# A change to a kernel

A Trainium2 kernel in raw Bass. Each change is traced through the code before it is run; then its result is given, and at the end why.

## The inputs

From the reference program:

~~~python
D_MODEL = 2048
BATCH = 1
SEQ = 256
DEPTH = 2
CHUNK = 64
N_MIXERS = 3
EPS = 1e-6
DA_HEAD_DIM = 128
DA_HEADS = D_MODEL // (2 * DA_HEAD_DIM)
DA_VALUE_DIM = 2 * DA_HEAD_DIM
Q_BLOCK = 128
S5_GROUP = 16
S5_GROUPS = D_MODEL // S5_GROUP
S5_STATE = 64
S5_DT_MIN = 0.001
S5_DT_MAX = 0.1
RET_QK_DIM = 256
RET_HEADS = D_MODEL // RET_QK_DIM
RET_V_DIM = 2 * RET_QK_DIM
ROPE_BASE = 10000.0
D_FF = 4 * D_MODEL
N_A = (DEPTH + N_MIXERS - 1) // N_MIXERS
N_B = (DEPTH + N_MIXERS - 2) // N_MIXERS
N_C = DEPTH // N_MIXERS
F32 = jnp.float32
DEPTH_2 = 1
FOX_HEAD_DIM = 128
FOX_WIDTH = D_MODEL // 2
FOX_HEADS = FOX_WIDTH // FOX_HEAD_DIM
RWKV_HEAD_DIM = 64
RWKV_WIDTH = D_MODEL // 2
RWKV_HEADS = RWKV_WIDTH // RWKV_HEAD_DIM
DECAY_LORA = max(32, int(round(D_MODEL ** 0.5 * 1.8 / 32)) * 32)
AAA_LORA = max(32, int(round(D_MODEL ** 0.5 * 1.8 / 32)) * 32)
RMS_EPS = 1e-6
GN_EPS = 64e-5
L2_EPS = 1e-12
FOX_COLS = sum(FOX_SIZES)
RWKV_COLS = sum(RWKV_SIZES)
def setup_inputs(seed=0):
    out = dict(first_inputs(seed))
    for name, value in second_inputs(seed + 1).items():
        if name != "x":
            out[name + "_2"] = value
    return out
def setup_inputs(seed=0):
    import zlib
    import numpy as np
    out = dict(_drawn_inputs(seed))
    spreads = {}
    factors = {'a_subln': 3.411,
     'b_a_re': 64.0,
     'b_a_im': 30.12,
     'b_log_dt': 36.576,
     'b_b_re': 41.192,
     'b_b_im': 44.288,
     'b_c_re': 42.984,
     'b_c_im': 45.912,
     'fox_forget_bias_2': 21.92,
     'rwkv_w2_2': 4.965,
     'rwkv_a0_2': 5.784,
     'rwkv_r_k_2': 3.746,
     'rwkv_ln_w_2': 4.389,
     'rwkv_ln_b_2': 8.0}
    for name, (base, spread) in spreads.items():
        noise = np.random.default_rng([zlib.crc32(name.encode()), seed]).standard_normal(out[name].shape)
        drawn = base * np.exp(spread * noise) if base else spread * noise
        out[name] = __import__('jax').numpy.asarray(drawn.astype(out[name].dtype))
    for name, factor in factors.items():
        out[name] = (out[name] * factor).astype(out[name].dtype)
    return out
~~~

## The kernel

This version passes the check below. Parts that the changes do not touch are left out, as marked.

~~~python
import math
from contextlib import ExitStack
import concourse.bass as bass
from concourse import mybir
F32 = mybir.dt.float32
F32R = mybir.dt.float32r
ALU = mybir.AluOpType
ACT = mybir.ActivationFunctionType
AX = mybir.AxisListType.X
P = 128
S = 256
MT = S // P
D = 2048
KT = D // P
NW = 512
UK = 2
# ... lines 17 to 32 left out
H1 = D // 2
# ... lines 34 to 37 left out
R_HD = 64
R_HEADS = H1 // R_HD
R_PAIRS = R_HEADS // 2
# ... lines 41 to 45 left out
TC = 64
LEVELS = 5
# ... lines 48 to 78 left out
    def mark(self, sem, ins, *name):
        self.passed += 1
        assert self.value[name] == self.passed, (name, self.passed, self.value[name])
        ins.then_inc(sem, 1)
# ... lines 83 to 125 left out
def rwkv_steps():
    pe, act, dve = [], [], [("one",)]
    for m in range(MT):
        pe += [("lin", m), ("cum", m), ("tot", m)] + [("T", m, i) for i in range(8)]
        act += [("decay",)] * (m == 0) + [("sqrt", m), ("sigw", m), ("sgH", m), ("siga", m)]
        act += [("sz", i) for i in range(MT)] * (m == 0)
        act += [("E2", m), ("E1", m), ("E0", m), ("E3", m), ("lam", m)] + [("T", m, i) for i in range(8)]
        dve += [("kk0", m), ("kk2", m), ("kks", m), ("kkm", m), ("kkr", m), ("kk", m), ("sgL", m)]
        dve += [("ka", m), ("k'", m), ("b", m), ("sum", m, 0), ("sum", m, 1), ("bo0", m), ("bo1", m), ("bon", m)]
        dve += [("kkh", m), ("rh", m), ("bh", m), ("kh", m), ("bt", m), ("kt", m)]
        dve += [("zz", i) for i in range(MT)] * (m == 0)
# ... lines 137 to 144 stand in the diff
            pe += [("Q", m, lv, k) for k in range(2)] + [("XQ", m, lv, k) for k in range(2)]
            dve += [("Q", m, lv, k) for k in range(2)]
            for k in range(2):
                dve += ([("X", m, lv, k)] if lv < LEVELS else []) + [("XT", m, lv, k)]
        if m:
            dve += ends[0]
        pe += [("U", m), ("W", m), ("M", m), ("R", m), ("N", m), ("Y", m), ("S", m, 0), ("O", m, 0), ("S", m, 1), ("O", m, 1)]
# ... lines 152 to 187 left out
def build(nc, I, out):
    with ExitStack() as ctx:
        def sb(name, shape, dt=F32):
            return ctx.enter_context(nc.sbuf_tensor(name, shape, dt))
        def sem(name):
            return ctx.enter_context(nc.semaphore(name))
# ... lines 194 to 198 left out
        def at(region, offset_kib, name, shape, dt=F32):
            base, size = regions[region]
            nbytes = 4 * math.prod(shape[1:])
            assert offset_kib * 1024 + nbytes <= size, (name, offset_kib, nbytes, size)
            return nc.alloc_sbuf_tensor_at(name, shape, dt, offset=base + int(offset_kib * 1024))
        X = sb("X", [P, MT, D])
# ... lines 205 to 250 left out
        eye = at("gain", 5.25, "eye", [P, S5_C])
# ... lines 252 to 285 left out
        kkrT = [at("mix", 16 * m, f"kkrT{m}", [P, R_PAIRS, 2, P]) for m in range(MT)]
        bkT = [at("mix", 16 * m + 8, f"bkT{m}", [P, R_PAIRS, 2, P]) for m in range(MT)]
# ... lines 288 to 295 left out
        kkh = [at("mix", 32, "kkh0", [P, H1]), at("hid", 0, "kkh1", [P, H1])]
# ... lines 297 to 299 left out
        A4 = [at("xt", 8 + 16 * e, f"A4{e}", [P, 8, 4, TC]) for e in range(2)]
        XA = at("stg", 0, "XA", [P, R_HEADS, TC])
        XT = at("stg", 4, "XT", [P, R_HEADS, TC])
        QQ = at("mix", 40, "QQ", [P, R_HEADS, TC])
        AV = at("mix", 44, "AV", [P, R_HEADS, R_HD])
        nU = at("stg", 0, "nU", [P, H1])
        nW = at("mix", 40, "nW", [P, H1])
# ... lines 307 to 312 stand in the diff
        prev = at("gain", 0, "prev", [P, MT, NW])
        lo = at("gain", 4, "lo", [P, MT, LC])
        lmu = at("gain", 5.75, "lmu", [P, 2 * LORA])
        fbias = at("gain", 6.5, "fbias", [P, F_HEADS])
        lf = at("gain", 6.75, "lf", [P, 3, MT, F_HEADS])
        gg = at("mix", 0, "gg", [P, 2, 2, MT, NW])
# ... lines 319 to 321 left out
        rsm = sb("rsm", [P, 10, R_HEADS])
        lamT = sb("lamT", [P, MT, R_PAIRS, 2])
# ... lines 324 to 326 left out
        eye64 = sb("eye64", [P, TC])
# ... lines 328 to 333 left out
        level = sb("level", [P, LEVELS + 2, P])
# ... lines 335 to 342 left out
        RPE, RACT, RDVE = Steps(rpe_names), Steps(ract_names), Steps(rdve_names)
        srs = sb("srs", [P, 3, S5_PAIRS])
        g_dram = nc.dram_tensor("g_scratch", (P, S5_L, S5_C, 2, S5_P), F32, kind="Internal").ap()
        f_dram = nc.dram_tensor("f_scratch", (2, P, S5_HP, 2, S5_L * S5_C), F32, kind="Internal").ap()
        k_dram = nc.dram_tensor("k_scratch", (2, 8, P, S5_L * S5_C), F32, kind="Internal").ap()
        r_dram = nc.dram_tensor("r_scratch", (P, S5_PAIRS, 2, S5_N), F32, kind="Internal").ap()
# ... lines 349 to 374 left out
        acc = [[ctx.enter_context(nc.psum_tensor(f"acc{a}{m}", [P, NW], F32)) for m in range(MT)] for a in range(2)]
        tp = [ctx.enter_context(nc.psum_tensor(f"tp{b}", [P, 2, S], F32)) for b in range(2)]
        wk = [ctx.enter_context(nc.psum_tensor(f"wk{b}", [P, 2, S], F32)) for b in range(2)]
# ... lines 378 to 392 left out
        x2_done = sem("x2_done")
        xn_done = sem("xn_done")
        group_done = sem("group_done")
        group_high = sem("group_high")
        group_free = sem("group_free")
        relu_done = sem("relu_done")
# ... lines 399 to 404 stand in the diff
        d_pe, d_act, d_dve = sem("d_pe"), sem("d_act"), sem("d_dve")
        out_done = sem("out_done")
        s5_in = sem("s5_in")
        s5_act = sem("s5_act")
        s5_step = sem("s5_step")
        s5_pool = sem("s5_pool")
# ... lines 411 to 436 left out
        gate_out = [sem("gate_out0"), sem("gate_out1")]
# ... lines 438 to 442 left out
        r_ln_in = sem("r_ln_in")
        r_pe, r_act, r_dve = sem("r_pe"), sem("r_act"), sem("r_dve")
# ... lines 445 to 455 left out
        def _(sp):
            t = Tally()
            def load(c, j, src):
                sp.wait_ge(split_done, c * UNITS + (j + 1))
                sp.dma_start(raw[:, j % RAW], src).then_inc(raw_in[j % RAW], 16)
# ... lines 461 to 467 left out
            def stream_mlp(w1, w2):
# ... lines 469 to 471 left out
                with sp.Fori(0, FB) as b:
# ... lines 473 to 475 left out
                    for c in range(4):
                        for j in range(UNITS):
                            rows = w2[bass.ds(b * D + j * UK * P, UK * P), c * NW:(c + 1) * NW]
                            load(b * 8 + (c0 + 4 + c), j, rows.rearrange("(k p) n -> p k n", p=P))
                t.chunk += 8 * FB
            def load_g(b):
                n = b % 3
                src = g_dram.rearrange("(h q e g) s c r p -> h (g s c) q e (r p)", h=2, e=2, g=2)
                for h in range(2):
                    sp.dma_start(gt[:, n, 2 * h:2 * h + 2].rearrange("p e r s -> p e (r s)"), src[h, :, b]).then_inc(gt_in[n], 16)
            def load_r(b):
                n = b % 4
                src = r_dram.rearrange("p (h q e) c s -> p h q (e c s)", h=2, e=2)[:, :, b]
                sp.dma_start(rt[:, n].rearrange("p (h e) c s -> p h (e c s)", h=2), src).then_inc(rt_in[n], 16)
            def load_f(b):
                n = b % 3
                src = f_dram.rearrange("h p (q e) r s -> p h q (e r s)", e=2)[:, :, b]
                sp.dma_start(ft[:, n].rearrange("p (h e) r s -> p h (e r s)", h=2), src).then_inc(ft_in[n], 16)
# ... lines 494 to 518 left out
            for q in range(QT):
                cols = slice(q * NW, (q + 1) * NW)
                sp.dma_start(X[:, :, cols], I["x"][0].rearrange("(m p) n -> p m n", p=P)[:, :, cols]).then_inc(x_in[q], 16)
# ... lines 522 to 543 left out
            for j in range(UNITS):
                rows = w[j * UK * P:(j + 1) * UK * P]
                sp.wait_ge(split_done, c0 * UNITS + j + 1)
                sp.dma_start(raw[:, j % RAW, :, 0:F_HEADS],
                             rows[:, 4 * H1:4 * H1 + F_HEADS].rearrange("(k p) n -> p k n", p=P)).then_inc(raw_in[j % RAW], 16)
                sp.dma_start(raw[:, j % RAW, :, F_HEADS:LC],
                             rows[:, 8 * H1 + F_HEADS:8 * H1 + LC].rearrange("(k p) n -> p k n", p=P)).then_inc(raw_in[j % RAW], 16)
# ... lines 551 to 570 left out
        def _(pool):
# ... lines 572 to 631 left out
            def s5_tables():
# ... lines 633 to 731 left out
                for i in range(S5_PAIRS // 8):
# ... lines 733 to 744 left out
                    rows = slice(64 * g + 16 * e, 64 * g + 16 * e + 16)
                    src = k_dram.rearrange("h q (a g c) n -> g c (h q a) n", a=4, g=2)[g][:, :, 0:(S5_L - e) * S5_C]
                    pool.dma_start(Tt[rows, :, e * S5_C:], src).then_inc(toep_in, 16)
                    if i == 5:
                        pool.dma_start(gain[:], norms[2].broadcast_to([P, D])).then_inc(gain_in, 16)
                for b in range(2):
                    pool.wait_ge(phases_out[b], 16 * 4)
                for q in range(QT):
                    h, cols = q // 2, slice((q % 2) * NW, (q % 2 + 1) * NW)
                    for m in range(MT):
                        pool.wait_ge(xn_done, MT * (QT * 2 + q) + m + 1)
                        rows = slice(64 * h + 32 * m, 64 * h + 32 * m + 32)
                        for e in range(S5_L):
                            pool.dma_start(U2[rows, e, cols], xn[e:P:S5_L, m, q * NW:(q + 1) * NW]).then_inc(u_in[q], 16)
# ... lines 759 to 773 left out
            def previous_tokens():
                for n in range(8):
# ... lines 776 to 780 left out
                    if n:
                        pool.dma_start(mixmu[:], I["rwkv_shift_mix_2"][:, n * NW:(n + 1) * NW].broadcast_to([P, NW])).then_inc(mixmu_in, 16)
            def delta_parameters():
                def bcast(name, dst, s):
                    pool.dma_start(dst, I[name].broadcast_to([P, H1])).then_inc(s, 16)
                pool.wait_ge(f_dve, FDVE["og", 1])
                for m in range(MT):
                    for v, (low, bias) in enumerate((("rwkv_w2_2", "rwkv_w0_2"), ("rwkv_a2_2", "rwkv_a0_2"))):
# ... lines 789 to 791 left out
                        pool.wait_ge(shift_out, 17)
                        bcast("rwkv_k_k_2", par[:], r_par_in)
                for m in range(MT):
                    if m:
                        pool.wait_ge(r_dve, RDVE["kt", m - 1])
                        bcast("rwkv_k_k_2", par[:], r_par_in)
                    pool.wait_ge(r_dve, RDVE["kk0", m])
                    bcast("rwkv_k_a_2", par[:], r_par_in)
                    pool.wait_ge(r_dve, RDVE["ka", m])
                    pool.dma_start(par[:], I["rwkv_r_k_2"].rearrange("o h n -> o (h n)").broadcast_to([P, H1])).then_inc(r_par_in, 16)
                pool.wait_ge(r_pe, RPE["L", 0])
                bcast("rwkv_ln_w_2", lnw[:], r_ln_in)
                bcast("rwkv_ln_b_2", lnb[:], r_ln_in)
            for n, g in enumerate(norms):
                if n:
                    pool.wait_ge(xn_done, MT * QT * n)
                if n == 5:
                    pool.wait_ge(mix_done, 2)
                if n == 2:
                    s5_tables()
                if n and n != 2:
                    pool.dma_start(gain[:], g.broadcast_to([P, D])).then_inc(gain_in, 16)
                if n == 4:
                    pool.dma_start(gain2[:], I["norm_gain_2"][0:1].broadcast_to([P, D])).then_inc(gain_in, 16)
# ... lines 816 to 823 left out
        def _(pe):
            t = Tally()
            def product(c, fill, par, aH, aL, mid=None, first=None, n=NW, between=None, slots=SLOTS):
                pe.wait_ge(acc_free, fill * 2 + 2)
                for j in range(UNITS):
# ... lines 829 to 835 left out
                    for u in range(UK):
                        k = j * UK + u
                        for m in range(MT):
                            rows, bank = slice(m * P, m * P + P), acc[par][m][:, 0:n]
# ... lines 840 to 842 left out
                    for u in range(UK):
                        k = j * UK + u
                        for m in range(MT):
                            rows, bank = slice(m * P, m * P + P), acc[par][m][:, 0:n]
# ... lines 847 to 1116 left out
            def first_unit(j):
# ... lines 1118 to 1121 left out
                for u in range(UK):
                    k = GLU_FIRST[j] * UK + u
                    for m in range(MT):
                        rows = slice(m * P, m * P + P)
# ... lines 1126 to 1128 left out
                for u in range(UK):
                    k = GLU_FIRST[j] * UK + u
                    for m in range(MT):
                        rows = slice(m * P, m * P + P)
# ... lines 1133 to 1236 left out
            C = [tp[0], tp[1], wk[0], wk[1]]
            C = [b[:].rearrange("p a s -> p (a s)") for b in C]
            B = [acc[0][0], acc[0][1], acc[1][0], acc[1][1]]
            B = [b[:] for b in B] + C
            def wait(name_act=None, name_dve=None):
                if name_act:
                    pe.wait_ge(r_act, RACT[name_act])
                if name_dve:
                    pe.wait_ge(r_dve, RDVE[name_dve])
            def prep_lin(m):
                pe.wait_ge(r_low_in[m], 64)
                wait(name_dve=("one",))
                if m:
                    wait(("T", m - 1, 7))
# ... lines 1251 to 1257 left out
            def prep_cum(m):
                wait(name_dve=("sgL", m))
                wait(("siga", m))
# ... lines 1261 to 1267 left out
            def prep_tot(m):
                wait(("E3", m))
# ... lines 1270 to 1272 left out
            def prep_turn(m, part):
                wait(("T", m, 3) if part else ("E3", m))
                pairs = ((kkh[m][:], "kkh"), (rr[:, m], "rh")) if part else ((E1[m][:], "bh"), (E2[m][:], "kh"))
                for i, (src, name) in enumerate(pairs):
                    wait(name_dve=(name, m))
                    for q in range(2):
                        if not part and i and q:
                            wait(("lam", m))
# ... lines 1281 to 1305 left out
            pe.wait_ge(r_act, RACT["T", 1, 7])
# ... lines 1307 to 1309 left out
            half = [slice(0, TC), slice(TC, P)]
            quads = [(a, b) for a in range(2) for b in range(2)]
            heads = sorted(range(R_HEADS), key=lambda h: (h % 8, h))
            nat = lambda h: 2 * (h % 8) + h // 8
            head = lambda h: slice(nat(h) * R_HD, (nat(h) + 1) * R_HD)
            for m in range(MT):
                for j in range(4):
                    if m:
                        if j == 2:
                            wait(("Y", m - 1, 1))
                        wait(name_dve=("O", m - 1, 1) if j == 3 else ("S", m - 1, 1))
# ... lines 1321 to 1325 left out
                    for pp in range(2):
                        for v in range(2):
                            for e, c in quads:
                                p = 2 * j + pp
                                o = B[b0 + e][half[c], (2 * pp + v) * P:(2 * pp + v + 1) * P]
                                last = nc.tensor.matmul(o, bkT[m][half[e], p, v, half[c]], kkrT[m][half[e], p, :, half[c]],
                                                        start=True, stop=True)
                    RPE.mark(r_pe, last, "A", m, j)
                wait(name_dve=("A", m, 0, 1))
                for p in range(R_PAIRS):
                    for e, c in quads:
# ... lines 1337 to 1346 stand in the diff
                    for k in range(2):
# ... lines 1348 to 1354 stand in the diff
                        wait(name_dve=("Q", m, lv, k))
                        for h in range(8 * k, 8 * k + 8):
# ... lines 1357 to 1373 stand in the diff
                    for c, e in quads:
                        cols = slice(p * P + 64 * e, p * P + 64 * e + 64)
                        last = nc.tensor.matmul(B[c][half[e], p * TC:(p + 1) * TC], nU[half[c], cols], bt[m][half[c], cols],
                                                start=True, stop=True)
                RPE.mark(r_pe, last, "M", m)
                for p in range(R_PAIRS):
                    for c, e in quads:
                        cols = slice(p * P + 64 * e, p * P + 64 * e + 64)
                        last = nc.tensor.matmul(B[4 + c][half[e], p * TC:(p + 1) * TC], nU[half[c], cols], A4[e][half[c], p, 1],
                                                start=True, stop=True)
                RPE.mark(r_pe, last, "R", m)
                wait(("W", m, 1))
                for p in range(R_PAIRS):
                    for c, e in quads:
                        cols = slice(p * P + 64 * e, p * P + 64 * e + 64)
                        nc.tensor.matmul(B[2 + c][half[e], p * TC:(p + 1) * TC], kr[half[c], m, cols], vr[half[c], m, cols],
                                         start=True, stop=False)
                    for c, e in quads:
                        cols = slice(p * P + 64 * e, p * P + 64 * e + 64)
                        last = nc.tensor.matmul(B[2 + c][half[e], p * TC:(p + 1) * TC], bt[m][half[c], cols], nW[half[c], cols],
# ... lines 1394 to 1404 left out
                for c in range(2):
                    if c == 0:
                        wait(("M", m, 1))
                        if m:
                            wait(name_dve=("S", m - 1, 1))
                    else:
                        wait(name_dve=("S", m, 0))
# ... lines 1412 to 1416 left out
                    wait(name_dve=("R", m, 1))
# ... lines 1418 to 1429 left out
            for c in range(4):
                for j in range(UNITS):
# ... lines 1432 to 1444 left out
                    for u in range(UK):
                        k = j * UK + u
                        for m in range(MT):
                            rows, bank = slice(m * P, m * P + P), acc[par][m][:]
# ... lines 1449 to 1451 left out
                    for u in range(UK):
                        k = j * UK + u
                        for m in range(MT):
                            rows, bank = slice(m * P, m * P + P), acc[par][m][:]
# ... lines 1456 to 1467 left out
            def last_high(j, m):
                for u in range(UK):
                    k, rows = j * UK + u, slice(m * P, m * P + P)
                    nc.tensor.matmul(acc[1][m][:], hH[:, k, rows], wH[:, j % SPLIT, u], start=k == 0, stop=False)
                    nc.tensor.matmul(acc[1][m][:], hL[:, k, rows], wH[:, j % SPLIT, u], start=False, stop=False)
            def last_low(j, m):
                for u in range(UK):
                    k, rows = j * UK + u, slice(m * P, m * P + P)
# ... lines 1476 to 1495 left out
        def _(act):
            t = Tally()
            def split(c, half, small=False, units=None):
                for j in units or range(half * HALF, half * HALF + HALF):
# ... lines 1500 to 1503 left out
                    nc.scalar.copy(wH[:, j % SPLIT, :, 0:n], raw[:, j % RAW, :, 0:n]).then_inc(high_done, 1)
# ... lines 1505 to 1548 left out
            def high(n, nh, bank, dst):
                act.wait_ge(group_done, n + 1)
                nc.scalar.copy(dst, tp[bank][:]).then_inc(group_high, 1)
# ... lines 1552 to 1637 left out
            act.dma_start(lamv[:], I["a_lambda"].rearrange("o a d -> o (a d)").broadcast_to([P, 4 * DA_HD])).then_inc(lam_in, 16)
# ... lines 1639 to 1766 left out
            nc.scalar.copy(rs4, tp[0][:, 0, 0:S5_L]).then_inc(rs_in, 1)
# ... lines 1768 to 1857 left out
            act.dma_start(mixmu[:], I["rwkv_shift_mix_2"][:, 0:NW].broadcast_to([P, NW])).then_inc(f_in, 16)
            act.dma_start(lmu[:], I["rwkv_shift_mix_2"][:, 4 * H1:].broadcast_to([P, 2 * LORA])).then_inc(f_in, 16)
            act.dma_start(fbias[:], I["fox_forget_bias_2"].broadcast_to([P, F_HEADS])).then_inc(f_in, 16)
# ... lines 1861 to 1875 left out
            def second_turned(c):
                if c < 4:
                    for g in range(2):
# ... lines 1879 to 1881 left out
                        nc.scalar.copy(dst[:, k:k + 2], tp[g][:]).then_inc(group_free, 1)
# ... lines 1883 to 1886 left out
            def second_out(c):
# ... lines 1888 to 1890 left out
                for m in range(MT):
                    r = rboth[:, m:m + 1]
                    src = acc[c % 2][m][:]
# ... lines 1894 to 1899 left out
                    if m == 0:
# ... lines 1901 to 1904 left out
                        if c >= 19:
                            act.wait_ge(gate_out[c % 2], 16 * ((c - 19) // 2 + 1))
                    if c == 4:
                        FACT.mark(f_act, nc.scalar.activation(lo[:, m], src[:, 0:LC], ACT.Copy, scale=r), "lo", m)
                    elif c > 16:
                        nc.scalar.activation(dst, src, ACT.Sigmoid, scale=r).then_inc(acc_free, 1)
                    else:
                        nc.scalar.activation(dst, src, ACT.Copy, scale=r).then_inc(acc_free, 1)
                if c > 16:
                    n = c - 17
                    act.wait_ge(acc_free, 2 * (f0 + 16 + n) + 6)
                    act.dma_start(gates[n // 4][:, :, (n % 4) * NW:(n % 4 + 1) * NW], stg[:, c % 2]).then_inc(gate_out[c % 2], 16)
# ... lines 1917 to 1947 left out
            C = [tp[0], tp[1], wk[0], wk[1]]
            C = [b[:].rearrange("p a s -> p (a s)") for b in C]
            B = [acc[0][0], acc[0][1], acc[1][0], acc[1][1]]
            B = [b[:] for b in B] + C
# ... lines 1952 to 1955 left out
            def prep_slot(p):
# ... lines 1957 to 1965 left out
                if s == 1:
                    act.wait_ge(r_dve, RDVE["kks", m])
                    RACT.mark(r_act, nc.scalar.activation(rsm[:, 1], rsm[:, 0], ACT.Sqrt), "sqrt", m)
                    act.wait_ge(r_pe, RPE["lin", m])
# ... lines 1970 to 1973 left out
                    act.wait_ge(r_act, RACT["sigw", m])
# ... lines 1975 to 1977 left out
                if s == 3:
                    act.wait_ge(r_dve, RDVE["sum", m, 1])
                    RACT.mark(r_act, nc.scalar.activation(E2[m][:], E1[m][:], ACT.Exp, scale=-NEG_DECAY), "E2", m)
                    RACT.mark(r_act, nc.scalar.activation(E1[m][:], E1[m][:], ACT.Exp, scale=NEG_DECAY), "E1", m)
# ... lines 1982 to 1984 left out
                if s == 6:
                    act.wait_ge(r_pe, RPE["tot", m])
                    RACT.mark(r_act, nc.scalar.activation(lamT[:, m].rearrange("p a c -> p (a c)"), C[3][:, 0:2 * R_PAIRS], ACT.Exp), "lam", m)
                if s in (7, 9):
                    if s == 7:
                        act.wait_ge(r_dve, RDVE["bt", m])
                    for i in range(2 * s - 14, 2 * s - 10):
                        dst = (bkT if i < 4 else kkrT)[m][:, 4 * (i % 2):4 * (i % 2) + 4, (i // 2) % 2]
                        act.wait_ge(r_pe, RPE["T", m, i])
                        RACT.mark(r_act, nc.scalar.copy(dst, C[i % 4].rearrange("p (a t) -> p a t", a=4)), "T", m, i)
            slot_chunks(prep_slot, lambda k: second_out(17 + k))
            t.fill += 24
            def high_half(k0):
                for g in range(4):
                    high(t.group + g, None, g % 2, xH[:, k0 + 2 * g:k0 + 2 * g + 2])
                t.group += 4
            high_half(0)
# ... lines 2002 to 2011 stand in the diff
                        RACT.mark(r_act, nc.scalar.mul(dst[:, q * NW:(q + 1) * NW], B[b0 + q], -1.0), name, m, q)
                if m:
                    end(m - 1)
                act.wait_ge(r_pe, RPE["M", m])
                for c in range(2):
                    RACT.mark(r_act, nc.scalar.copy(MM[:, c].rearrange("p a s -> p (a s)"), B[c]), "M", m, c)
                act.wait_ge(r_pe, RPE["Y", m])
                for q in range(2):
                    RACT.mark(r_act, nc.scalar.copy(yy[m][:, q * NW:(q + 1) * NW], B[6 + q]), "Y", m, q)
            for b in range(2):
                act.wait_ge(gate_out[b], 64)
# ... lines 2023 to 2069 left out
        def _(dve):
            t = Tally()
            def split(c, half, small=False, units=None):
                for j in units or range(half * HALF, half * HALF + HALF):
                    dve.wait_ge(high_done, c * UNITS + (j + 1))
                    n = LC if small else NW
                    nc.vector.tensor_tensor(wL[:, j % SPLIT, :, 0:n], raw[:, j % RAW, :, 0:n],
                                            wH[:, j % SPLIT, :, 0:n].bitcast(F32), ALU.subtract).then_inc(split_done, 1)
# ... lines 2078 to 2120 left out
            def low(nh, bank, dH, dL):
                dve.wait_ge(group_high, nh + 1)
                nc.vector.tensor_tensor(dL, tp[bank][:], dH.bitcast(F32), ALU.subtract).then_inc(group_free, 1)
# ... lines 2124 to 2135 left out
            def lead_gain(q, g=gain, fill=None, glu=None):
                cols = slice(q * NW, (q + 1) * NW)
                for m in range(MT):
# ... lines 2139 to 2142 left out
                    nc.vector.tensor_tensor(xn[:, m, cols], X[:, m, cols], g[:, cols], ALU.mult).then_inc(xn_done, 1)
# ... lines 2144 to 2175 left out
            def add_to_x(c, par, cols):
                done(c)
                for m in range(MT):
                    nc.vector.tensor_tensor(X[:, m, cols], X[:, m, cols], acc[par][m][:], ALU.add).then_inc(acc_free, 1)
# ... lines 2180 to 2230 left out
            for q in range(QT):
# ... lines 2232 to 2234 left out
                for m in range(MT):
                    cols = slice(q * NW, (q + 1) * NW)
                    nc.vector.tensor_tensor(xn[:, m, cols], X[:, m, cols], spread, ALU.mult).then_inc(xn_done, 1)
# ... lines 2238 to 2243 left out
            lv = lamv[:].rearrange("p (a b) d -> p a b d", b=2)
            nc.vector.tensor_tensor(lamp[:], lv[:, :, 0], lv[:, :, 1], ALU.mult).then_inc(lam_step, 1)
# ... lines 2246 to 2250 left out
            def first_root(i):
# ... lines 2252 to 2255 left out
                if i == 3:
                    dve.wait_ge(lam_exp, 1)
                    nc.vector.tensor_tensor(nlam, lame[:, 1:2], lame[:, 0:1], ALU.subtract).then_inc(lam_step, 1)
# ... lines 2259 to 2396 left out
            def phases():
                dve.wait_ge(s5_turn, 1)
                for g in range(2):
                    half = slice(64 * g, 64 * g + 64)
                    src = wk[0][half].rearrange("p a s -> p (a s)")[:, 0:3 * P].rearrange("p (v s g) -> p v s g", v=3, g=2)
                    nc.vector.tensor_copy(srs[half], src[:, :, :, g]).then_inc(s5_back, 1)
            def turned_matrices(b, dst, sign):
                for g in range(2):
                    half = slice(64 * g, 64 * g + 64)
                    src = wk[b % 2][half].rearrange("p a s -> p (a s)").rearrange("p (s g c) -> p s g c", g=2, c=S5_C)
# ... lines 2407 to 2439 left out
            def kernels(h):
# ... lines 2441 to 2445 left out
                src = wk[h][:].rearrange("p a s -> p (a s)").rearrange("p (q n) -> p q n", q=8)
# ... lines 2447 to 2528 left out
            for k in range(S5_B + 5):
# ... lines 2530 to 2534 left out
                if k >= 6 and k % 2 == 0:
# ... lines 2536 to 2538 left out
                    nc.vector.tensor_tensor(tokens(hL), acc[1][1][:].rearrange("p (k s n) -> p k s n", k=2, s=S5_L),
                                            tokens(hH).bitcast(F32), ALU.subtract).then_inc(group_free, 1)
# ... lines 2541 to 2550 left out
            def glu(c):
# ... lines 2552 to 2554 left out
                for m in range(MT):
# ... lines 2556 to 2560 left out
                    nc.vector.tensor_tensor(X[:, m, cols], X[:, m, cols], g, ALU.add).then_inc(glu_added, 1)
# ... lines 2562 to 2611 left out
            def shift_mix(n):
# ... lines 2613 to 2619 left out
                nc.vector.tensor_tensor(o, prev[:], stg[:, c % 2], ALU.subtract).then_inc(shift_mul, 1)
# ... lines 2621 to 2669 left out
            slot_chunks(slot, lambda k: None)
            C = [tp[0], tp[1], wk[0], wk[1]]
            C = [b[:].rearrange("p a s -> p (a s)") for b in C]
            B = [acc[0][0], acc[0][1], acc[1][0], acc[1][1]]
            B = [b[:] for b in B] + C
            hd = lambda t: t.rearrange("p (h n) -> p h n", n=R_HD)
# ... lines 2676 to 2681 stand in the diff
            def own(*name):
                dve.wait_ge(r_dve, RDVE[name])
            def normed_keys(m):
                if m:
                    dve.wait_ge(r_pe, RPE["T", m - 1, 7])
                kk = kkh[m]
                dve.wait_ge(r_par_in, 16 * (3 * m + 1))
                step(TT(kk[:], kr[:, m], par[:], ALU.mult), "kk0", m)
                own("kk0", m)
                step(TT(tmp[:], kk[:], kk[:], ALU.mult), "kk2", m)
                own("kk2", m)
                step(nc.vector.tensor_reduce(rsm[:, 0], hd(tmp[:]), AX, ALU.add), "kks", m)
            def keys_scaled(m):
                kk = kkh[m]
                dve.wait_ge(r_act, RACT["sqrt", m])
# ... lines 2697 to 2700 left out
                step(TT(hd(kk[:]), hd(kk[:]), wide(rsm[:, 2]), ALU.mult), "kk", m)
                dve.wait_ge(r_act, RACT["sgH", m])
                step(TT(sgL[m][:], sg[m][:], sgH[m][:].bitcast(F32), ALU.subtract), "sgL", m)
            def keys_mixed(m):
                dve.wait_ge(r_act, RACT["siga", m])
# ... lines 2706 to 2711 left out
            def running(m):
                dve.wait_ge(r_pe, RPE["cum", m])
# ... lines 2714 to 2724 left out
            def decayed(m):
                dve.wait_ge(r_act, RACT["E3", m])
# ... lines 2727 to 2730 left out
            def prep_slot(p):
# ... lines 2732 to 2734 left out
                if p == 10:
                    for i in range(MT):
                        dve.wait_ge(r_act, RACT["sz", i])
# ... lines 2738 to 2782 left out
            def end_gated(m):
# ... lines 2784 to 2786 left out
                dve.wait_ge(r_act, RACT["sd", m])
# ... lines 2788 to 2792 left out
                step(TT(y[:], y[:], lnw[:], ALU.mult), "yw", m)
                own("yw", m)
                step(TT(y[:], y[:], lnb[:], ALU.add), "yb", m)
                own("yb", m)
                step(TT(y[:], y[:], y2[:], ALU.add), "yv", m)
                own("yv", m)
                step(TT(zb[:, m], zb[:, m], y[:], ALU.mult), "ob", m)
            low_half(0, range(2))
            for m in range(MT):
                for j in range(4):
                    if m == 0 and j == 2:
                        low_half(0, range(2, 4))
                        t.high += 4
                        t.group += 4
                    dve.wait_ge(r_pe, RPE["A", m, j])
                    b0 = (0, 2, 6, 4)[j]
                    for e in range(2):
                        dst = A4[e][:, 2 * j:2 * j + 2].rearrange("p a (v w) t -> p (a v) w t", v=2)
# ... lines 2811 to 2829 stand in the diff
                        dve.wait_ge(r_pe, RPE["Q", m, lv, k])
                        step(TT(QQ[:, h8], eight(B[k]), over(level[:, lv + 1, 0:TC]), ALU.mult), "Q", m, lv, k)
                    for k in range(2):
# ... lines 2833 to 2840 stand in the diff
                    end_square(0)
                    end_sums(0)
                    end_gated(0)
                dve.wait_ge(r_pe, RPE["R", m])
                for c in range(2):
                    dst = kkrT[m][:, :, 1, c * TC:(c + 1) * TC]
                    step(TT(dst, dst, eight(B[4 + c]), ALU.add), "R", m, c)
                for c in range(2):
# ... lines 2849 to 2851 left out
                    if c or m:
                        dve.wait_ge(r_pe, RPE["O", m, 0] if c else RPE["O", m - 1, 1])
                    else:
                        dve.wait_ge(shift_mul, 17)
                    step(TT(new, ST[:, c], lamT[:, m, :, c:c + 1].broadcast_to([P, R_PAIRS, R_HD]), ALU.mult), "sl", m, c)
                    dve.wait_ge(r_pe, RPE["N", m])
                    own("sl", m, c)
                    step(TT(new, new, eight(B[2 + c]), ALU.add), "sn", m, c)
                    dve.wait_ge(r_pe, RPE["S", m, c])
                    own("sn", m, c)
                    step(TT(new, new, eight(B[c]), ALU.add), "S", m, c)
                dve.wait_ge(r_pe, RPE["O", m, 1])
                dve.wait_ge(r_act, RACT["Y", m, 1])
# ... lines 2865 to 2882 left out
            def gated(c, g):
                dve.wait_ge(unit_used, (c0 + c) * UNITS + ((g + 1) * HALF + SPLIT))
                dve.wait_ge(gates_in[c % 2], 32 * (c // 2 + 1))
                for m in range(MT):
                    v = gg[:, c % 2, g, m]
                    TT(v, v, acc[g][m][:], ALU.mult).then_inc(acc_free, 1)
            def mixed(c):
# ... lines 2890 to 2893 left out
                for m in range(MT):
                    TT(stg[:, c % 2, m], gg[:, c % 2, 0, m], gg[:, c % 2, 1, m], ALU.add).then_inc(mix_done, 1)
# ... lines 2896 to 2917 left out
            for m in range(MT):
                dve.wait_ge(last_done, m + 1)
                nc.vector.tensor_tensor(X[:, m, cols], X[:, m, cols], acc[1][m][:], ALU.add).then_inc(acc_free, 1)
                dve.wait_ge(acc_free, 2 * (t.fill + 3) + 5 + m)
                nc.vector.tensor_tensor(xn[:, m, cols], X[:, m, cols], gain[:, cols], ALU.mult).then_inc(xn_done, 1)
# ... lines 2923 to 2951 left out
~~~

## The check

Each version is built for the chip and then run in the instruction-level simulator with its race detector on. The run must end, and the outputs must be finite and agree with the reference within bounds. A version can fail by a data race, a semaphore race, a deadlock, NaN or inf, wrong values, a read of memory that it has not written, or a refusal by the build. The simulator fills memory that was never written with NaN and refuses most reads of bytes that still belong to an earlier tile. The race detector takes semaphore waits and drains, with what follows from them, as order. Queue order serves between TensorE's matmuls and transposes, except in the row-tile case below; on another engine it does not order a compute instruction's write after an earlier compute instruction's read, whatever the distance. It also counts as data races, when nothing orders them, two engines on one PSUM bank and 32-partition quadrant, reads included; two matmuls from different row tiles of one tiling mode into one bank and quadrant; and two Pool instructions in which different Q7 cores both read or both write the same 16 partitions, the cores being counted from each operand's start partition. A wait on an engine's compute instruction covers its earlier compute instructions. Most reads of SBUF or PSUM bytes last written under another tensor's name are refused, padding included.

## Change 1, to the kernel above

~~~diff
--- before.py
+++ after.py
@@ -137,8 +137,8 @@
     ends = [[("mu", m), ("nm", m), ("yc", m), ("y2", m), ("vs", m), ("bv", m), ("sr", m), ("yn", m), ("yw", m),
              ("yb", m), ("yv", m), ("ob", m)] for m in range(MT)]
     for m in range(MT):
-        pe += [("A", m, j) for j in range(4)] + [("L", m), ("AV", m)]
-        act += [("AV", m, e) for e in range(2)]
+        pe += [("A", m, j) for j in range(4)] + [("L", m), ("LT", m), ("AV", m)]
+        act += [("eye", m, e) for e in range(2)] + [("AV", m, e) for e in range(2)]
         dve += [("A", m, j, e) for j in range(4) for e in range(2)]
         dve += [(name, m, k) for k in range(2) for name in ("x0", "xi")] + [(name, m, k) for k in range(2) for name in ("xt0", "xti")]
         for lv in range(1, LEVELS + 1):
@@ -307,6 +307,7 @@
         MM = at("mix", 44, "MM", [P, 2, R_PAIRS, R_HD])
         ST = at("gain", 0, "ST", [P, 2, R_PAIRS, R_HD])
         yy = [at("hid", 4, "yy0", [P, H1]), at("mix", 32, "yy1", [P, H1])]
+        kkF = [at("hid", 4, "kkF0", [P, H1]), at("mix", 32, "kkF1", [P, H1])]
         y2 = at("mix", 36, "y2", [P, H1])
         lnw = at("mix", 8, "lnw", [P, H1])
         lnb = at("mix", 12, "lnb", [P, H1])
@@ -399,6 +400,7 @@
         const_a = sem("const_a")
         const_b = sem("const_b")
         mask_step = sem("mask_step")
+        kk_in = sem("kk_in")
         lam_in = sem("lam_in")
         lam_step = sem("lam_step")
         lam_exp = sem("lam_exp")
@@ -1337,10 +1339,16 @@
                         last = nc.tensor.matmul(B[e][half[c], p * TC:(p + 1) * TC], kkrT[m][half[e], p, 0, half[c]],
                                                 bkT[m][half[e], p, 0, half[c]], start=True, stop=True)
                 RPE.mark(r_pe, last, "L", m)
+                wait(name_dve=("A", m, 1, 1))
+                for p in range(R_PAIRS):
+                    for e, c in quads:
+                        last = nc.tensor.matmul(B[2 + e][half[1 - c], p * TC:(p + 1) * TC], bkT[m][half[e], p, 0, half[c]],
+                                                kkrT[m][half[e], p, 0, half[c]], start=True, stop=True)
+                RPE.mark(r_pe, last, "LT", m)
                 wait(name_dve=("A", m, 3, 1))
                 for h in range(R_HEADS):
                     for c in range(2):
-                        last = nc.tensor.matmul(B[6 + h // 8][half[c], (h % 8) * TC:(h % 8 + 1) * TC], A4[h // 8][half[c], h % 8, 2],
+                        last = nc.tensor.matmul(B[6 + h // 8][half[1 - c], (h % 8) * TC:(h % 8 + 1) * TC], A4[h // 8][half[c], h % 8, 2],
                                                 vr[half[c], m, head(h)], start=True, stop=True)
                 RPE.mark(r_pe, last, "AV", m)
                 for lv in range(1, LEVELS + 1):
@@ -1348,7 +1356,7 @@
                         wait(name_dve=("X", m, lv - 1, k) if lv > 1 else ("xi", m, k))
                         for h in range(8 * k, 8 * k + 8):
                             for c in range(2):
-                                last = nc.tensor.matmul(B[k][half[c], (h % 8) * TC:(h % 8 + 1) * TC], A4[k][half[c], h % 8, 0],
+                                last = nc.tensor.matmul(B[k][half[1 - c], (h % 8) * TC:(h % 8 + 1) * TC], A4[k][half[c], h % 8, 0],
                                                         XA[half[c], h], start=True, stop=True)
                         RPE.mark(r_pe, last, "Q", m, lv, k)
                     for k in range(2):
@@ -1357,17 +1365,19 @@
                             cols = slice((h % 8) * TC, (h % 8 + 1) * TC)
                             if lv < LEVELS:
                                 for c in range(2):
-                                    nc.tensor.matmul(B[2 + k][half[c], cols], XT[half[c], h], QQ[half[c], h], start=True, stop=True)
+                                    nc.tensor.matmul(B[2 + k][half[c], cols], XT[half[1 - c], h], QQ[half[1 - c], h], start=True, stop=True)
                             for c in range(2):
-                                last = nc.tensor.matmul(B[4 + k][half[c], cols], QQ[half[c], h], XT[half[c], h], start=True, stop=True)
+                                last = nc.tensor.matmul(B[4 + k][half[1 - c], cols], QQ[half[1 - c], h], XT[half[1 - c], h],
+                                                        start=True, stop=True)
                         RPE.mark(r_pe, last, "XQ", m, lv, k)
                 wait(("AV", m, 1), ("XT", m, LEVELS, 1))
+                pe.wait_ge(kk_in, 32 * (m + 1))
                 for name, b0 in (("U", 0), ("W", 2)):
                     for h in heads:
                         for c in range(2):
-                            src = kkh[m][half[c], head(h)] if name == "U" else AV[half[c], h]
+                            src = kkF[m][half[1 - c], head(h)] if name == "U" else AV[half[1 - c], h]
                             last = nc.tensor.matmul(B[b0 + nat(h) // 8][half[c], (nat(h) % 8) * TC:(nat(h) % 8 + 1) * TC],
-                                                    XT[half[c], h], src, start=True, stop=True)
+                                                    XT[half[1 - c], h], src, start=True, stop=True)
                     RPE.mark(r_pe, last, name, m)
                 wait(("U", m, 1))
                 for p in range(R_PAIRS):
@@ -2002,10 +2012,24 @@
             def end(m):
                 act.wait_ge(r_dve, RDVE["vs", m])
                 RACT.mark(r_act, nc.scalar.activation(rsm[:, 5], rsm[:, 4], ACT.Sqrt, bias=gn_eps, scale=1.0 / R_HD), "sd", m)
+            def half_turned(m):
+                for c in range(2):
+                    rows = [slice(TC * g, TC * g + TC) for g in (c, 1 - c)]
+                    act.dma_start(kkF[m][rows[0]], kkh[m][rows[1]]).then_inc(kk_in, 16)
+            act.wait_ge(r_pe, RPE["T", 1, 7])
+            half_turned(0)
             for m in range(MT):
+                if m == 0:
+                    for b in range(2):
+                        act.wait_ge(gate_out[b], 64)
+                for e, x in enumerate((XA, XT)):
+                    RACT.mark(r_act, nc.scalar.copy(x[:], eye64[:].unsqueeze(1).broadcast_to([P, R_HEADS, TC])), "eye", m, e)
                 act.wait_ge(r_pe, RPE["AV", m])
                 for e in range(2):
                     RACT.mark(r_act, nc.scalar.copy(AV[:, 8 * e:8 * e + 8].rearrange("p a s -> p (a s)"), B[6 + e]), "AV", m, e)
+                if m == 0:
+                    act.wait_ge(kk_in, 32)
+                    half_turned(1)
                 for name, dst, b0 in (("U", nU, 0), ("W", nW, 2)):
                     act.wait_ge(r_pe, RPE[name, m])
                     for q in range(2):
@@ -2676,6 +2700,7 @@
             wide = lambda t: t.unsqueeze(2).broadcast_to([P, R_HEADS, R_HD])
             over = lambda t: t.unsqueeze(1).broadcast_to([P, 8, TC])
             eight = lambda b: b.rearrange("p (a t) -> p a t", a=8)
+            blocks_of = lambda t, lv, e: t.rearrange("p h (n e w) -> p h n e w", e=2, w=1 << lv)[:, :, :, e]
             TT = nc.vector.tensor_tensor
             def step(ins, *name):
                 RDVE.mark(r_dve, ins, *name)
@@ -2811,19 +2836,19 @@
                         step(TT(dst, B[b0 + e].rearrange("p (a w t) -> p a w t", a=4, w=2),
                                 mask2[:, :, 0:TC].unsqueeze(1).broadcast_to([P, 4, 2, TC]), ALU.mult), "A", m, j, e)
                 dve.wait_ge(r_pe, RPE["L", m])
-                if m == 0:
-                    for b in range(2):
-                        dve.wait_ge(gate_out[b], 64)
                 for k in range(2):
-                    h8 = slice(8 * k, 8 * k + 8)
-                    step(TT(XA[:, h8], eight(B[k]), over(level[:, 0, 0:TC]), ALU.mult), "x0", m, k)
+                    dve.wait_ge(r_act, RACT["eye", m, 0])
+                    x, l = blocks_of(XA[:, 8 * k:8 * k + 8], 0, 0), over(level[:, 0, 0:TC])
+                    step(TT(x, blocks_of(eight(B[k]), 0, 0), blocks_of(l, 0, 0), ALU.mult), "x0", m, k)
                     own("x0", m, k)
-                    step(TT(XA[:, h8], XA[:, h8], over(eye64[:]), ALU.add), "xi", m, k)
+                    step(TT(x, x, blocks_of(over(eye64[:]), 0, 0), ALU.add), "xi", m, k)
+                dve.wait_ge(r_pe, RPE["LT", m])
                 for k in range(2):
-                    h8 = slice(8 * k, 8 * k + 8)
-                    step(TT(XT[:, h8], A4[k][:, :, 0], over(level[:, 1, 0:TC]), ALU.mult), "xt0", m, k)
+                    dve.wait_ge(r_act, RACT["eye", m, 1])
+                    x, l = blocks_of(XT[:, 8 * k:8 * k + 8], 0, 1), over(level[:, 1, 0:TC])
+                    step(TT(x, blocks_of(eight(B[2 + k]), 0, 1), blocks_of(l, 0, 1), ALU.mult), "xt0", m, k)
                     own("xt0", m, k)
-                    step(TT(XT[:, h8], XT[:, h8], over(eye64[:]), ALU.add), "xti", m, k)
+                    step(TT(x, x, blocks_of(over(eye64[:]), 0, 1), ALU.add), "xti", m, k)
                 for lv in range(1, LEVELS + 1):
                     for k in range(2):
                         h8 = slice(8 * k, 8 * k + 8)
@@ -2833,8 +2858,10 @@
                         h8 = slice(8 * k, 8 * k + 8)
                         dve.wait_ge(r_pe, RPE["XQ", m, lv, k])
                         if lv < LEVELS:
-                            step(TT(XA[:, h8], XA[:, h8], eight(B[2 + k]), ALU.subtract), "X", m, lv, k)
-                        step(TT(XT[:, h8], XT[:, h8], eight(B[4 + k]), ALU.subtract), "XT", m, lv, k)
+                            x = blocks_of(XA[:, h8], lv, 0)
+                            step(TT(x, x, blocks_of(eight(B[2 + k]), lv, 0), ALU.subtract), "X", m, lv, k)
+                        x = blocks_of(XT[:, h8], lv, 1)
+                        step(TT(x, x, blocks_of(eight(B[4 + k]), lv, 1), ALU.subtract), "XT", m, lv, k)
                 if m:
                     end_mean(0)
                     end_centre(0)
~~~

### Trace

1. Hunks in diff order.
- Steps lists: PE gains `("LT", m)` between L and AV; ACT gains `("eye", m, e)` before AV.
- Allocation: `kkF` at hid 4 (m=0) and mix 32 (m=1), the places of `yy`.
- New semaphore `kk_in`.
- PE: new group LT into B[2], B[3], reading `bkT[m]` and `kkrT[m]`; the outputs of AV and Q, and the XT half of XQ with its operands, move to swapped halves; U reads `kkF`, after `kk_in`.
- ACT: `half_turned` DMAs, eye copies into XA and XT, and the `gate_out` waits that DVE loses.
- DVE: `blocks_of`; x0/xi and xt0/xti work on blocks; XT starts from B[2+k] after LT; X and XT updates touch blocks only.

2. Step counts. PE issues A×4, L, LT, AV, and the list says the same. ACT issues eye 0, eye 1, AV 0, AV 1, then U and W copies. `mark` asserts this order, and it holds. The DVE list keeps x0, xi per k, then xt0, xti per k, which is the code's order.

3. Could LT mix row tiles in one bank and quadrant? Output is `B[2 + e][half[1 - c]]`, with inputs on `half[e]`. Bank 2 only gets row half 0 and bank 3 only row half 1. AV writes `half[1 - c]` from rows `half[c]`, so each output half has one row half. Q is the same. XQ's X part writes `half[c]` from `half[1 - c]`; U and W write `half[c]` from `half[1 - c]`, the same pairing. XQ's XT part stays in one half, in banks 4 and 5. Earlier users of those banks (A) were evacuated by DVE: LT waits for `("A", m, 1, 1)`, whose j=1 banks are 2 and 3. AV's wait on `("A", m, 3, 1)` covers all earlier DVE steps. No bank conflict appears here.

4. Half bookkeeping. Chunk c of L lands in `half[c]` (XA), chunk c of LT in `half[1-c]` (XT). Q puts chunk c in `half[1-c]`, matching `QQ[half[1-c]]` beside `XT[half[1-c]]`. The X update returns to `half[c]`, the XT update to `half[1-c]`. U then contracts XT and kkF on `half[1-c]`, and kkF holds kkh with its halves exchanged: c=0 writes rows 0-63 from rows 64-127, c=1 the reverse. AV lands on `half[1-c]` too. Operand partitions agree. The masks' contents are on lines left out.

5. Who initialises XA and XT? ACT copies eye64 over all 16 heads; DVE waits for `RACT["eye", m, 0]` and `["eye", m, 1]` before its in-place blocks. For m=0 the gates DMAs out of stg are awaited by ACT (`gate_out[b], 64`) before eye. For m=1, eye overwrites stg 0-8, where nU (0-4) was read by M and R of m=0, and XT by U and W; ACT has waited for `RPE["Y", 0]`, later than all of those. XA's last Q reads are earlier as well. This closes.

6. The kkF copies. `half_turned(0)` follows `RPE["T", 1, 7]`; PE waited for DVE's kkh of both m before the transposes that read them, so the source is final. `half_turned(1)` writes mix 32-36, which is kkh0. Its readers are the transposes (done) and the first copy, covered by `act.wait_ge(kk_in, 32)`. PE's waits are 32 for m=0 and 64 for m=1; the second pair starts only after 32, so each value means all of its DMAs landed, as the Trainium skill's DMA page asks with increments of 16. yy[0] overwrites kkF0 only after Y of m=0, past U. Other tenants of hid 4-8 are on omitted lines.

7. What else uses the bytes that LT reads? `bkT` for m=0 is `at("mix", 16 * m + 8, ...)`, shape [P, 8, 2, 128]: 2048 fp32, 8 KiB, so mix 8-16 KiB. `lnw = at("mix", 8, ...)` takes 8-12 KiB and `lnb` 12-16 KiB. The Pool code, not altered by the diff, is:
`pool.wait_ge(r_pe, RPE["L", 0])`
`bcast("rwkv_ln_w_2", lnw[:], r_ln_in)`
`bcast("rwkv_ln_b_2", lnb[:], r_ln_in)`.
In the kernel before, the readers of bkT[0] were A (j=0..3) and L, so L's mark closed the buffer.

8. Question: is LT of m=0 ordered before those DMA writes? LT reads `bkT[m][half[e], p, 0, half[c]]` for p=0..7. Each p takes 256 fp32, 1 KiB: p=0..3 lie in lnw's 8-12 KiB, p=4..7 in lnb's 12-16 KiB. LT is issued after L's mark, and its own mark raises r_pe by one more. The Pool wait is satisfied at L's value, one short of LT's. First trip: PE completes L, r_pe reaches RPE["L",0], Pool issues the lnw load, while PE is issuing 32 LT matmuls. The last trip, p=7, reads mix 15-16 KiB, which the lnb load writes. PE does not wait for r_ln_in at LT, and Pool does not wait for LT. Nothing in either direction orders the DMA write and the matmul read.

9. Might an earlier Pool wait cover it? The preceding waits printed are `RDVE["ka", m]` and earlier, all from preparation, before LT. They impose nothing later than L. For m=1, bkT[1] sits at mix 24-32 KiB, away from these loads, so only m=0 is affected.

10. Weighing. Steps, bank pairings, eye initialisation and kkF copies close on printed lines. The lnw/lnb loads against LT of m=0 form an unordered write and read of SBUF on every schedule, since the missing edge is structural. Wrong values, or a read of bytes under lnw's name, could follow if the load lands early, but the race is the failure that is certain. Forecast: a data race on mix 8-16 KiB.

Verdict before the run: it fails with a data race (chance of passing: 4 in 100).

### Result

The version failed with a data race.

~~~text
RaceCondition: Single-core race (core 0)
WRITE(lnw_161) without proper synchronization with prior op READ(bkT0_123) which is PE instruction #12716, but this WRITE is only synchronized with PE instructions through #12715. The current op is SDMA packets on SWDGE queue 0 (qPoolDynamic) engines 0,1,2,3,4,5,6,7,8,9,10,11,12,13,14,15 (#115 on engine 0).
Prior Instruction I-17797 :  PE Matmult wait:S[r_dve]>=49 out=[dt.float32@acc10_set+32768:[[512, 64], [1, 64]]] in=[dt.float32@kkrT0_121_set:[[2048, 64], [1, 64]], dt.float32@bkT0_123_set:[[2048, 64], [1, 64]]] start_tensor_calc=True stop_tensor_calc=True tile_size=(64, 64) tile_position=(0, 64) 
Current Instruction I-3116 :  PL DMACopy wait:S[r_pe]>=27 out=[dt.float32@lnw_161_set:[[1024, 128], [1, 1024]]] in=[dt.float32@in_rwkv_ln_w_2_dram_set:[[0, 128], [1, 1024]]] queue=qPoolDynamic mode=Copy oob_is_err=True cce_op=AluOpType.bypass single_packet=False ant_dge_precooked=False  update:S[r_ln_in]+=16
~~~

## Trying a fix

Step 8 found it. The current DMA into lnw waits for r_pe>=27, which is RPE["L", 0]; PE #12716 is the first LT matmul, reading bkT0 after r_dve>=49, while that wait covers only through #12715. The Pool wait must name the last reader, LT.

~~~diff
--- before.py
+++ after.py
@@ -802,5 +802,5 @@
                     pool.wait_ge(r_dve, RDVE["ka", m])
                     pool.dma_start(par[:], I["rwkv_r_k_2"].rearrange("o h n -> o (h n)").broadcast_to([P, H1])).then_inc(r_par_in, 16)
-                pool.wait_ge(r_pe, RPE["L", 0])
+                pool.wait_ge(r_pe, RPE["LT", 0])
                 bcast("rwkv_ln_w_2", lnw[:], r_ln_in)
                 bcast("rwkv_ln_b_2", lnb[:], r_ln_in)
~~~

LT's mark sits on its last matmul, so both the lnw and lnb writes now follow every read of bkT0. No count or space changes. LT waits only for DVE's A steps, so no cycle through r_ln_in appears. The remaining risk is a fault that the race hid, above all on omitted tenants of hid 4 to 8 KiB or in the mask contents; the printed halves, banks and eye writes close, so passing is likely. Chance of passing: 82 in 100.

The patched version passed the check.

With Pool's wait moved to LT the check passes, so it found no further fault behind the race; the patched version was not run on a chip. The patch cures the fault for both `lnw` and `lnb`, which share the wait. It gives up only the overlap of those loads with LT and keeps the whole change. "Every read of bkT0" holds for the printed lines. No other printed wait needs mending.

## Why change 1 failed

The check's rule decides the case: a write must be ordered after every earlier read of the same bytes, and a wait on an engine's compute instruction covers that instruction and the engine's earlier compute instructions, none after it. Before the change L was the last printed reader of `bkT[0]`, so Pool's wait on L protected both loads.

The Trainium skill's overview calls unsynchronised access to the same memory a real hazard, so on a chip LT could read normalisation weights in place of the `bkT[0]` values. Whether the DMA would land early enough was not tested.

The trace in hindsight. The trace's forecast was right. Steps 7 and 8 decided it by setting the new LT reads beside Pool's unchanged wait on L.

One detail in step 8 is false: "The last trip, p=7, reads mix 15-16 KiB". LT reads only index 0 of the third axis, so p=7 touches 15 to 15.5 KiB. That still lies inside `lnb`, and the finding stands.

Step 4 left the mask contents open and step 6 the other tenants of hid 4 to 8 KiB. The patched version, which differs from the failing one only in Pool's wait, passed, and that settles both for the simulator.

To carry over. When a change adds a later read of a buffer whose bytes are reused, find everything that releases those bytes for the next write and check that it orders the write after the new last reader, through that reader's mark, a later one of the same engine, or another chain of waits.
